# A change to a kernel

A Trainium2 kernel in Tile. Each change is traced through the code before it is run; then its result is given, and at the end why.

## The inputs

From the reference program:

~~~python
D_MODEL = 1024
BATCH = 1
SEQ = 1024
DEPTH = 1
N_MIXERS = 3
CONF_CONV_WIDTH = 31
POOL_WINDOWS = (2, 4, 8, 16)
POOL_GROUPS = len(POOL_WINDOWS)
POOL_GROUP_DIM = D_MODEL // POOL_GROUPS
SHORT_CONV_WIDTH = 3
FFN_CONV_WIDTH = 3
D_FF = 2816
RMS_EPS = 1e-6
LN_EPS = 1e-5
N_A = (DEPTH + N_MIXERS - 1) // N_MIXERS
N_B = (DEPTH + N_MIXERS - 2) // N_MIXERS
N_C = (DEPTH + N_MIXERS - 3) // N_MIXERS
GRID_W = 64
CTX_LEN = 256
D_HYENA = 512
HYENA_ORDER = 2
FILTER_EMB = 33
FILTER_WIDTH = 64
FILTER_TARGET = 1e-2
FAST_DECAY_PCT = 0.3
SLOW_DECAY_PCT = 1.5
N_HEADS = 4
HEAD_DIM = 64
D_ATTN = N_HEADS * 2 * HEAD_DIM
ROPE_BASE = 10000.0
Q_BLOCK = 128
D_FF_2 = ((8 * D_MODEL + 3 * 256 - 1) // (3 * 256)) * 256
EPS = 1e-6
OFF_Q = (HYENA_ORDER + 1) * D_HYENA
OFF_K = OFF_Q + D_ATTN
OFF_V = OFF_K + D_ATTN
OFF_G = OFF_V + D_ATTN
N_COLS = OFF_G + 2 * D_MODEL
_drawn_inputs = setup_inputs
def setup_inputs(seed=0):
    out = dict(first_inputs(seed))
    for name, value in second_inputs(seed + 1).items():
        if name != "x":
            out[name + "_2"] = value
    return out
def setup_inputs(seed=0):
    import zlib
    import numpy as np
    out = dict(_drawn_inputs(seed))
    spreads = {}
    factors = {'norm_pre_mix': 3.341,
     'norm_post_mix': 3.104,
     'norm_post_ffn': 3.889,
     'a_pw1_b': 7.538,
     'a_dw_b': 4.524,
     'a_ln_g': 2.956,
     'a_ln_b': 8.0,
     'a_pw2_b': 4.796,
     'f_dw_b': 6.905,
     'b_ada_2': 3.563,
     'g_mix_pre_2': 2.903,
     'g_mix_post_2': 4.299,
     'g_ffn_pre_2': 2.918,
     'g_ffn_post_2': 4.327,
     'hy_conv_b_2': 8.0,
     'hy_f_freq_2': 8.0,
     'lambda_q1_2': 4.681,
     'lambda_k1_2': 55.733,
     'att_subln_g_2': 36.738,
     'lambda_q2_2': 8.0,
     'lambda_k2_2': 8.0}
    for name, (base, spread) in spreads.items():
        noise = np.random.default_rng([zlib.crc32(name.encode()), seed]).standard_normal(out[name].shape)
        drawn = base * np.exp(spread * noise) if base else spread * noise
        out[name] = __import__('jax').numpy.asarray(drawn.astype(out[name].dtype))
    for name, factor in factors.items():
        out[name] = (out[name] * factor).astype(out[name].dtype)
    return out
~~~

## The kernel

This version passes the check below. Parts that the changes do not touch are left out, as marked.

~~~python
import math
from contextlib import ExitStack
import numpy as np
import concourse.bass as bass
import concourse.tile as tile
from concourse import mybir
from concourse.masks import make_identity
F32 = mybir.dt.float32
F32R = mybir.dt.float32r
AF = mybir.ActivationFunctionType
ALU = mybir.AluOpType
AX = mybir.AxisListType
P = 128
T = 1024
HT = 512
NM = 8
HALVES = (slice(0, HT), slice(HT, T))
VEC_PARTS = [
    ("npre", 8), ("npost", 8), ("npre_f", 8), ("npost_f", 8),
    ("pw1_b", 16), ("dw_w", 248), ("dw_b", 8), ("ln_g", 8), ("ln_b", 8), ("pw2_b", 8),
    ("fdw_w", 132), ("fdw_b", 44),
    ("gmixpre", 8), ("gmixpost", 8), ("gffnpre", 8), ("gffnpost", 8),
# ... lines 23 to 25 left out
VOFF = {}
NV = 0
# ... lines 28 to 30 left out
class Net:
    def __init__(self, tc, a, out, stop=None, dbg=None):
        self.tc, self.nc, self.a, self.out = tc, tc.nc, a, out
        self.stop, self.dbg = stop, dbg or {}
    def pool(self, ctx, name, bufs=1, space=None, side=None):
        kw = {} if space is None else {"space": space}
        if side:
            kw["side"] = side
        if space is not bass.MemoryType.DRAM:
            kw["reuse_waits"] = "tile"
        return ctx.enter_context(self.tc.tile_pool(name=name, bufs=bufs, **kw))
    def dump(self, name, tiles, w=T):
        if name in self.dbg:
            for m, t in enumerate(tiles):
                if t.dtype == F32R:
                    t = t.bitcast(F32)
                self.nc.sync.dma_start(self.dbg[name][m], t[:, t.shape[-1] - w :])
    def vec(self, name, j=0, n=1):
        o = VOFF[name] + j
        return self.vecs[:, o : o + n]
    def weight(self, src, name, where=None):
        nc, r = self.nc, self.ring
        raw = r.tile([P, T], F32, tag="wr", name=f"wr_{name}", bufs=self.ring_raw)
        nc.sync.dma_start(raw, src)
        if where is None:
            hi = r.tile([P, T], F32R, tag="wh", name=f"wh_{name}", bufs=self.ring_n)
            lo = r.tile([P, T], F32R, tag="wl", name=f"wl_{name}", bufs=self.ring_n)
        else:
            hi, lo = where(f"wh_{name}", F32R), where(f"wl_{name}", F32R)
        nc.scalar.copy(hi, raw)
        nc.gpsimd.tensor_tensor(out=lo, in0=raw, in1=hi.bitcast(F32), op=ALU.subtract)
        return hi, lo
    def mm3(self, ps, lh, ll, rh, rl, first, last):
        mm = self.nc.tensor.matmul
        mm(ps, lh, rh, start=first, stop=False)
        mm(ps, lh, rl, start=False, stop=False)
        mm(ps, ll, rh, start=False, stop=last)
    def gemm(self, ps, w, rhs, nk=8, koff=0):
        wh, wl = w
        for k in range(nk):
            c = slice((koff + k) * P, (koff + k + 1) * P)
            self.mm3(ps, wh[:, c], wl[:, c], rhs[0][k], rhs[1][k], k == 0, k == nk - 1)
    def sumsq(self, aps, name):
        nc = self.nc
        acc = self.small.tile([P, HT], F32, tag="ssq", name=f"ssq_{name}", bufs=2)
        for m, ap in enumerate(aps):
            if m == 0:
                nc.scalar.activation(acc, ap, AF.Square)
            else:
                sq = self.small.tile([P, HT], F32, tag="sq", name=f"sq_{name}_{m}", bufs=2)
                nc.scalar.activation(sq, ap, AF.Square)
                nc.vector.tensor_tensor(out=acc, in0=acc, in1=sq, op=ALU.add)
        return acc
    def rstd(self, acc, eps, name, inv_n=None, w=HT):
        nc, nb = self.nc, w // P
        ps = self.psm.tile([P, HT], F32, tag="st", name=f"st_{name}", bufs=2)
        ones = self.ones_d if inv_n is None else inv_n
        for j in range(nb):
            nc.tensor.matmul(ps[:, j : j + 1], acc[:, j * P : (j + 1) * P], ones[:, 0:1], start=True, stop=True)
        r = self.small.tile([P, nb], F32, tag="rst", name=f"rst_{name}", bufs=2)
        nc.vector.tensor_scalar(out=r, in0=ps[:, 0:nb], scalar1=eps, scalar2=None, op0=ALU.add)
        r2 = self.small.tile([P, nb], F32, tag="rst2", name=f"rst2_{name}", bufs=2)
        nc.gpsimd.tensor_tensor(out=r2, in0=r, in1=self.mhalf[:, 0:nb], op=ALU.pow)
        return self.bcast(r2, nb, name)
    def bcast(self, r, nb, name):
        nc = self.nc
        dg = self.small.tile([P, nb, P], F32, tag="diag", name=f"dg_{name}", bufs=1)
        nc.vector.tensor_tensor(
            out=dg, in0=self.ident.unsqueeze(1).broadcast_to([P, nb, P]),
            in1=r.unsqueeze(2).broadcast_to([P, nb, P]), op=ALU.mult,
        )
        pb = self.psm.tile([P, HT], F32, tag="st", name=f"stb_{name}", bufs=2)
        nc.tensor.matmul(pb[:, : nb * P], self.ones, dg.rearrange("p a b -> p (a b)"), start=True, stop=True)
        return pb
    def split(self, hi, lo, src, sh, lo_eng=None):
        nc = self.nc
        if sh is None:
            nc.scalar.copy(hi, src)
            (lo_eng or nc.vector).tensor_tensor(out=lo, in0=src, in1=hi.bitcast(F32), op=ALU.subtract)
        else:
            nc.scalar.activation(hi, src, AF.Identity, bias=sh, scale=1.0)
            nc.vector.scalar_tensor_tensor(out=lo, in0=src, scalar=sh, in1=hi.bitcast(F32), op0=ALU.add, op1=ALU.subtract)
    def pre_norm(self, x, A, sh, hs, H, name, w=HT):
        nc = self.nc
        r = self.rstd(self.sumsq([t[:, hs] for t in x], name), 1e-6, name)
        for m in range(NM):
            v = self.small.tile([P, HT], F32, tag="nv", name=f"nv_{name}_{m}", bufs=3)
            nc.vector.scalar_tensor_tensor(out=v, in0=x[m][:, hs], scalar=A[:, m : m + 1], in1=r, op0=ALU.mult, op1=ALU.mult)
            self.split(H[0][m][:, hs], H[1][m][:, hs], v, sh[:, m : m + 1])
    def post_norm(self, y, x, G, hs, name):
        nc = self.nc
        r = self.rstd(self.sumsq([t[:, hs] for t in y], name), 1e-6, name)
        for m in range(NM):
            v = self.small.tile([P, HT], F32, tag="nv", name=f"pv_{name}_{m}", bufs=3)
            nc.vector.scalar_tensor_tensor(out=v, in0=y[m][:, hs], scalar=G[:, m : m + 1], in1=r, op0=ALU.mult, op1=ALU.mult)
            nc.vector.tensor_tensor(out=x[m][:, hs], in0=x[m][:, hs], in1=v, op=ALU.add)
    def new_h(self, name):
        hh = [self.hp.tile([P, T], F32R, tag="hh", name=f"hh_{name}_{m}", bufs=NM) for m in range(NM)]
        hl = [self.hp.tile([P, T], F32R, tag="hl", name=f"hl_{name}_{m}", bufs=NM) for m in range(NM)]
        return hh, hl
    def half(self, H, hs):
        return [t[:, hs] for t in H[0]], [t[:, hs] for t in H[1]]
    def cond(self, name, new=None):
        nc = self.nc
        t = new(f"c_{name}") if new else self.gv.tile([P, T], F32, tag=f"c_{name}", name=f"c_{name}")
        nc.sync.dma_start(t, self.a[name].unsqueeze(0).broadcast_to([P, T]))
        nc.scalar.activation(t, t, AF.Silu)
        return t
    def gemv(self, wname, dst, c, js):
        for j in js:
            w = self.gv.tile([P, T], F32, tag="gw", name=f"gw_{wname}_{j}", bufs=2)
            self.nc.sync.dma_start(w, self.a[wname][j])
            self.dot(w, w, c, dst[:, j : j + 1])
    def vadd(self, dst, a, b):
        self.nc.vector.tensor_tensor(out=dst, in0=a, in1=b, op=ALU.add)
    def gain(self, dst, sc, g):
        self.nc.vector.scalar_tensor_tensor(out=dst, in0=sc, scalar=1.0, in1=g, op0=ALU.add, op1=ALU.mult)
    def run(self):
        with ExitStack() as ctx:
# ... lines 150 to 155 left out
            with ExitStack() as c:
# ... lines 157 to 162 left out
                with ExitStack() as c1:
                    H = self.mixer1(c1)
                if self.stop == "mixer1":
                    return
                with ExitStack() as c1:
                    H = self.ffn1(c1, H)
# ... lines 169 to 178 left out
            with ExitStack() as c:
# ... lines 180 to 185 left out
                with ExitStack() as c1:
                    H = self.mixer2(c1)
# ... lines 188 to 191 left out
    def setup(self, ctx):
        nc = self.nc
        cp = self.cp = self.pool(ctx, "const")
        self.vecs = cp.tile([P, NV], F32, tag="vecs", name="vecs")
        nc.sync.dma_start(self.vecs, self.a["vecs"])
        self.ident = cp.tile([P, P], F32, tag="ident", name="ident")
        make_identity(nc, self.ident)
        self.ones = cp.tile([P, P], F32, tag="ones", name="ones")
        nc.vector.memset(self.ones, 1.0)
        self.ones_d = cp.tile([P, P], F32, tag="onesd", name="ones_d")
        nc.vector.memset(self.ones_d, 1.0 / T)
        self.ones_h = cp.tile([P, 1], F32, tag="onesh", name="ones_h")
        nc.vector.memset(self.ones_h, 1.0 / P)
        self.mhalf = cp.tile([P, 8], F32, tag="mhalf", name="mhalf")
        nc.vector.memset(self.mhalf, -0.5)
        self.mod = cp.tile([P, 48], F32, tag="mod", name="mod")
        self.ada = cp.tile([P, 48], F32, tag="ada", name="ada")
        self.adac = cp.tile([P, 16], F32, tag="adac", name="adac")
        self.der = cp.tile([P, 9 * 8], F32, tag="der", name="der")
        dp = self.pool(ctx, "dram", space=bass.MemoryType.DRAM)
        d = lambda name, shape: dp.tile(shape, F32, tag=name, name=name)
# ... lines 213 to 227 left out
    def dv(self, i):
        return self.der[:, 8 * i : 8 * i + 8]
    def mixer1(self, ctx):
# ... lines 231 to 234 left out
        x = [pa.tile([P, T], F32, tag="A", name=f"x_{m}", bufs=NM) for m in range(NM)]
# ... lines 236 to 242 left out
        H = self.new_h("h1")
        for hi, hs in enumerate(HALVES):
            self.pre_norm(x, self.dv(0), mod[:, 0:8], hs, H, f"n1{hi}")
        self.dump("h1h", H[0])
        self.dump("h1l", H[1])
        u = [pb.tile([P, 32 + T], F32, tag="B", name=f"u_{m}", bufs=NM) for m in range(NM)]
        cv = [pa.tile([P, T], F32, tag="A", name=f"cv_{m}", bufs=NM) for m in range(NM)]
        for m in range(NM):
            nc.gpsimd.memset(u[m][:, 0:32], 0.0)
            wg = self.weight(a["pw1"][8 + m], f"pw1g{m}")
            wa = self.weight(a["pw1"][m], f"pw1a{m}")
            pg = self.psg.tile([P, T], F32, tag="mm", name=f"pg_{m}", bufs=2)
            pA = self.psg.tile([P, T], F32, tag="mm", name=f"pA_{m}", bufs=2)
            sg = pb.tile([P, T], F32, tag="sg", name=f"sg_{m}", bufs=2)
            for hs in HALVES:
                self.gemm(pg[:, hs], wg, self.half(H, hs))
                nc.scalar.activation(sg[:, hs], pg[:, hs], AF.Sigmoid, bias=self.vec("pw1_b", 8 + m), scale=1.0)
            for hs in HALVES:
                self.gemm(pA[:, hs], wa, self.half(H, hs))
# ... lines 262 to 270 left out
        H = self.new_h("h2")
        for hi, hs in enumerate(HALVES):
            self.layer_norm(cv, hs, H, f"ln{hi}")
        self.dump("h2h", H[0])
# ... lines 275 to 279 left out
        y = [pb.tile([P, 32 + T], F32, tag="B", name=f"y_{m}", bufs=NM)[:, 0:T] for m in range(NM)]
        x = [pa.tile([P, T], F32, tag="A", name=f"xr_{m}", bufs=NM) for m in range(NM)]
        for m in range(NM):
            nc.sync.dma_start(x[m], a["xT"][m])
        for hi, hs in enumerate(HALVES):
            for m in range(NM):
                w = self.weight(a["pw2"][m], f"pw2_{hi}_{m}")
                ps = self.psg.tile([P, HT], F32, tag="dn", name=f"py_{hi}_{m}", bufs=2)
                self.gemm(ps, w, self.half(H, hs))
                nc.scalar.activation(y[m][:, hs], ps, AF.Identity, bias=self.vec("pw2_b", m), scale=1.0)
        self.dump("y1", y)
        H = self.new_h("h3")
        for hi, hs in enumerate(HALVES):
            self.post_norm(y, x, self.dv(1), hs, f"r1{hi}")
            self.pre_norm(x, self.dv(2), mod[:, 24:32], hs, H, f"n2{hi}")
# ... lines 295 to 298 left out
        return H
    def conv31(self, acc, u, m, hs):
        nc = self.nc
        w = lambda k: self.vec("dw_w", m * 31 + k)
        src = lambda k: u[:, 2 + k + hs.start : 2 + k + hs.stop]
        nc.vector.tensor_scalar(out=acc[:, hs], in0=src(30), scalar1=w(30), scalar2=self.vec("dw_b", m), op0=ALU.mult, op1=ALU.add)
        for k in range(30):
            nc.vector.scalar_tensor_tensor(out=acc[:, hs], in0=src(k), scalar=w(k), in1=acc[:, hs], op0=ALU.mult, op1=ALU.add)
    def layer_norm(self, cv, hs, H, name):
        nc = self.nc
        pm = self.psm.tile([P, HT], F32, tag="st", name=f"mu_{name}", bufs=2)
        for m in range(NM):
            nc.tensor.matmul(pm, self.ones_d, cv[m][:, hs], start=m == 0, stop=m == NM - 1)
        for m in range(NM):
            nc.vector.tensor_tensor(out=cv[m][:, hs], in0=cv[m][:, hs], in1=pm, op=ALU.subtract)
        r = self.rstd(self.sumsq([t[:, hs] for t in cv], name), 1e-5, name)
        for m in range(NM):
            v = self.small.tile([P, HT], F32, tag="nv", name=f"lv_{name}_{m}", bufs=3)
            nc.vector.scalar_tensor_tensor(out=v, in0=cv[m][:, hs], scalar=self.vec("ln_g", m), in1=r, op0=ALU.mult, op1=ALU.mult)
            s = self.small.tile([P, HT], F32, tag="nv", name=f"ls_{name}_{m}", bufs=3)
            nc.scalar.activation(s, v, AF.Silu, bias=self.vec("ln_b", m), scale=1.0)
            self.split(H[0][m][:, hs], H[1][m][:, hs], s, None)
    def down(self, grp, G, Y, first, last, name):
        nc = self.nc
        wd = [self.weight(self.a[name][i], f"{name}{i}") for i in grp]
        order = [(hs, m) for hs in HALVES for m in range(NM)] if last else [(hs, m) for m in range(NM) for hs in HALVES]
        for hs, m in order:
            ps = self.psg.tile([P, HT], F32, tag="dn", name=f"pd_{name}_{grp[0]}_{m}_{hs.start}", bufs=2)
            c = slice(m * P, (m + 1) * P)
            for n, i in enumerate(grp):
                gh, gl = G[i]
                self.mm3(ps, wd[n][0][:, c], wd[n][1][:, c], gh[:, hs], gl[:, hs], n == 0, n == len(grp) - 1)
            if first:
                nc.scalar.copy(Y[m][:, hs], ps)
            else:
                nc.vector.tensor_tensor(out=Y[m][:, hs], in0=Y[m][:, hs], in1=ps, op=ALU.add)
    def ffn(self, up, dn, nf, Y, n=2, hook=None):
        groups = [list(range(i, min(i + n, nf))) for i in range(0, nf, n)]
        G = {}
        for gi, grp in enumerate(groups):
            for i in grp:
                if i not in G:
                    G[i] = up(i)
            if gi + 1 < len(groups):
                j = groups[gi + 1][0]
                G[j] = up(j)
            self.down(grp, G, Y, gi == 0, gi == len(groups) - 1, dn)
            for i in grp:
                del G[i]
            if hook:
                hook(gi)
    def ffn1(self, ctx, H):
# ... lines 351 to 353 left out
        NT = 14
        Y = [yp.tile([P, T], F32, tag="Y", name=f"y2_{m}", bufs=NM) for m in range(NM)]
        c2, cc = (self.cond(n, lambda m: tp.tile([P, T], F32, tag="T", name=m, bufs=NT)) for n in ("c2", "cctx"))
        def up(i):
            v = []
            for kind in range(2):
                ch = i + 22 * kind
                w = self.weight(a["up1"][ch], f"up1_{ch}")
                ps = self.psg.tile([P, T], F32, tag="mm", name=f"pu_{ch}", bufs=2)
                for hs in HALVES:
                    self.gemm(ps[:, hs], w, self.half(H, hs))
                t = tp.tile([P, T], F32, tag="T", name=f"fv_{ch}", bufs=NT)
                wv = lambda k: self.vec("fdw_w", 3 * ch + k)
                nc.scalar.activation(t, ps, AF.Identity, bias=self.vec("fdw_b", ch), scale=wv(2))
                for k in (1, 0):
                    s = 2 - k
                    nc.vector.scalar_tensor_tensor(
                        out=t[:, s:], in0=ps[:, : T - s], scalar=wv(k), in1=t[:, s:], op0=ALU.mult, op1=ALU.add)
                v.append(t)
            nc.scalar.activation(v[0], v[0], AF.Silu)
            nc.vector.tensor_tensor(out=v[1], in0=v[0], in1=v[1], op=ALU.mult)
            gh = tp.tile([P, T], F32R, tag="T", name=f"fgh_{i}", bufs=NT)
            gl = tp.tile([P, T], F32R, tag="T", name=f"fgl_{i}", bufs=NT)
            self.split(gh, gl, v[1], None)
            return gh, gl
        def hook(gi):
            js = range(6 * gi, min(6 * gi + 6, 48))
            for j in js:
                w = tp.tile([P, T], F32, tag="T", name=f"gwa_{j}", bufs=NT)
                nc.sync.dma_start(w, a["ada_w"][j])
                if j < 16:
                    jk = tp.tile([P, T], F32, tag="T", name=f"gja_{j}", bufs=NT)
                    self.dot(jk, w, cc, self.adac[:, j : j + 1])
                self.dot(w, w, c2, self.ada[:, j : j + 1])
# ... lines 388 to 396 left out
        x = [tp.tile([P, T], F32, tag="T", name=f"x2_{m}", bufs=NT) for m in range(NM)]
# ... lines 398 to 400 left out
        H = self.new_h("h4")
        for hi, hs in enumerate(HALVES):
            self.post_norm(Y, x, self.dv(3), hs, f"r2{hi}")
            self.pre_norm(x, self.dv(4), ada[:, 0:8], hs, H, f"n3{hi}")
        for m in range(NM):
# ... lines 406 to 411 left out
    def ffn2(self, ctx, H):
# ... lines 413 to 415 left out
        NT = 10
        Y = [yp.tile([P, T], F32, tag="Y", name=f"y4_{m}", bufs=NM) for m in range(NM)]
        def up(i):
            wg = self.weight(a["gate2"][i], f"g2_{i}")
            pg = self.psg.tile([P, T], F32, tag="mm", name=f"pg2_{i}", bufs=2)
            t = tp.tile([P, T], F32, tag="T", name=f"s2_{i}", bufs=NT)
            gh = tp.tile([P, T], F32R, tag="T", name=f"g2h_{i}", bufs=NT)
            gl = tp.tile([P, T], F32R, tag="T", name=f"g2l_{i}", bufs=NT)
# ... lines 424 to 427 left out
            pu = self.psg.tile([P, T], F32, tag="mm", name=f"pu2_{i}", bufs=2)
# ... lines 429 to 434 left out
        x = [tp.tile([P, T], F32, tag="T", name=f"x4_{m}", bufs=NT) for m in range(NM)]
        for m in range(NM):
            nc.sync.dma_start(x[m], self.d_x3[m])
        for hi, hs in enumerate(HALVES):
            self.post_norm(Y, x, self.dv(8), hs, f"r4{hi}")
            for m in range(NM):
                nc.sync.dma_start(self.out[m][:, hs], x[m][:, hs])
        self.dump("y4", Y)
    def dot(self, junk, w, c, dst):
        self.nc.vector.tensor_tensor_reduce(
            out=junk, in0=w, in1=c, op0=ALU.mult, op1=ALU.add, scale=1.0, scalar=0.0, accum_out=dst)
    def const_r(self, pool, src, shape, tag, name, bufs=1):
        t = pool.tile(shape, F32R, tag=tag, name=name, bufs=bufs)
        self.nc.gpsimd.dma_start(t, src)
        return t
    def sin(self, pool, ps, bias, freq, outs, name):
        nc = self.nc
        C = 12582912.0
        s = pool.tile([P, T], F32, tag="sn", name=f"sn_{name}")
        k = pool.tile([P, T], F32, tag="snk", name=f"snk_{name}")
# ... lines 455 to 462 left out
    def filters(self, ctx):
# ... lines 464 to 466 left out
        w1 = fp.tile([66, P], F32, tag="w1", name="hw1")
        nc.sync.dma_start(w1, a["hw1"])
        z = fp.tile([66, T], F32, tag="z", name="hz")
        nc.sync.dma_start(z, a["k_z"])
        w2 = fp.tile([P, P], F32, tag="w2", name="hw2")
        nc.sync.dma_start(w2, a["hw2"])
        h1 = fp.tile([P, T], F32, tag="h1", name="hh1")
        p1 = ps.tile([P, T], F32, tag="ml", name="p1")
# ... lines 475 to 477 left out
        p2 = ps.tile([P, T], F32, tag="ml", name="p2")
        for hs in HALVES:
            nc.tensor.matmul(p2[:, hs], w2, h1[:, hs], start=True, stop=True)
        hd = [fp.tile([65, T], F32, tag=f"hd{d}", name=f"hd{d}") for d in range(2)]
        for d in range(2):
            nc.gpsimd.memset(hd[d][64:65, :], 1.0)
        self.sin(fp, p2, self.vec("hb2"), self.vec("hfreq"), [(hd[0][0:64], slice(0, 64)), (hd[1][0:64], slice(64, P))], "2")
        w3 = fp.tile([65, 2048], F32, tag="w3", name="hw3")
        nc.sync.dma_start(w3, a["hw3"])
        delta = fp.tile([P, 512], F32, tag="delta", name="delta")
        nc.sync.dma_start(delta, a["k_delta"].unsqueeze(0).broadcast_to([P, 512]))
        tneg = fp.tile([P, 16], F32, tag="tneg", name="tneg")
        nc.sync.dma_start(tneg, a["k_tneg"])
        db = fp.tile([1, 1024], F32, tag="db", name="db")
        nc.sync.dma_start(db, a["hdb"].unsqueeze(0))
        f1 = self.const_r(fp, a["k_f1"], [P, 8, P], "f1", "f1")
        for n in range(2):
            for g in range(8):
                parts = []
                for d in range(2):
                    pf = ps.tile([P, 512], F32, tag="pf", name=f"pf_{n}_{g}_{d}", bufs=2)
                    lh = hd[d].rearrange("p (r g) -> p g r", g=8)[:, g]
                    nc.tensor.matmul(pf, lh, w3[:, n * 1024 + d * 512 : n * 1024 + d * 512 + 512], start=True, stop=True)
                    dec = fp.tile([P, 512], F32, tag="dec", name=f"dec_{n}_{g}_{d}", bufs=2)
                    nc.scalar.activation(dec, delta, AF.Exp, scale=tneg[:, d * 8 + g : d * 8 + g + 1])
                    f = fp.tile([P, 512], F32, tag="f", name=f"f_{n}_{g}_{d}", bufs=2)
                    nc.vector.tensor_tensor(out=f, in0=pf, in1=dec, op=ALU.mult)
                    if g == 0 and d == 0:
                        nc.vector.tensor_tensor(out=f[0:1], in0=f[0:1], in1=db[:, n * 512 : n * 512 + 512], op=ALU.add)
                    hi = fp.tile([P, 512], F32R, tag="fhi", name=f"fhi_{n}_{g}_{d}", bufs=4)
                    lo = fp.tile([P, 512], F32R, tag="flo", name=f"flo_{n}_{g}_{d}", bufs=4)
                    self.split(hi, lo, f, None, nc.gpsimd)
                    parts.append((hi, lo))
                for ri in range(2):
                    pr = ps.tile([P, 512], F32, tag="pr", name=f"pr_{n}_{g}_{ri}", bufs=2)
                    for d in range(2):
                        self.mm3(pr, f1[:, 4 * d + 2 * ri], f1[:, 4 * d + 2 * ri + 1], parts[d][0], parts[d][1], d == 0, d == 1)
                    ev = fp.tile([P, 512], F32, tag="fev", name=f"fev_{n}_{g}_{ri}", bufs=3)
                    nc.scalar.copy(ev, pr)
                    nc.sync.dma_start(self.d_fs[n][ri, 8 * g : 8 * g + 8].rearrange("b j c -> (b j) c"), ev)
        for n in range(2):
            for j in range(16):
                hi, lo = self.spec_in(fp, self.d_fs[n], j, f"f{n}_{j}", nc.gpsimd)
                f2 = self.const_r(fp, a["k_fg"][j][:, 0:2], [P, 2, P], "f2", f"f2_{n}_{j}", 3)
                pr = ps.tile([P, 512], F32, tag="pr", name=f"pq_{n}_{j}", bufs=2)
                self.mm3(pr, f2[:, 0], f2[:, 1], hi, lo, True, True)
                ev = fp.tile([P, 512], F32, tag="fev", name=f"fe2_{n}_{j}", bufs=3)
                nc.scalar.copy(ev, pr)
                nc.sync.dma_start(self.d_f[n][:, j], ev)
    def spec_in(self, pool, src, j, name, eng=None):
        nc = self.nc
        raw = pool.tile([P, 512], F32, tag="xr", name=f"xr_{name}", bufs=3)
        nc.sync.dma_start(raw, src.rearrange("r b j c -> (r b) j c")[:, j])
        return self.split_new(pool, raw, "x", name, eng)
    def split_new(self, pool, raw, tag, name, eng=None, bufs=2):
        w = raw.shape[-1]
        hi = pool.tile([P, w], F32R, tag=f"{tag}h", name=f"{tag}h_{name}", bufs=bufs)
        lo = pool.tile([P, w], F32R, tag=f"{tag}l", name=f"{tag}l_{name}", bufs=bufs)
        self.split(hi, lo, raw, None, eng)
        return hi, lo
    def hyena(self, hp):
# ... lines 539 to 541 left out
        tile_ = lambda tag, name, bufs, dt=F32: hp.tile([P, 512], dt, tag=tag, name=name, bufs=bufs)
        bank = lambda name: self.psm.tile([P, 512], F32, tag="st", name=name, bufs=2)
# ... lines 544 to 547 left out
        def forward(n, g, z):
            for ri in range(2):
                pr = bank(f"ps1_{n}_{g}_{ri}")
                self.mm3(pr, f1[:, 2 * ri], f1[:, 2 * ri + 1], z[0], z[1], True, True)
                ev = tile_("ev", f"ev_{n}_{g}_{ri}", 2)
                nc.scalar.copy(ev, pr)
                nc.sync.dma_start(rows(self.d_s[n], ri, g), ev)
        def spec_a(n, j):
            r = raw(f"xr_{n}_{j}", flat(self.d_s[n])[:, j])
            k = self.const_r(hp, a["k_fg"][j], [P, 6, P], "fg", f"fg_{n}_{j}", 2)
            fa = self.load(tile_("fa", f"fa_{n}_{j}", 2), self.d_f[n][:, j])
            fb = tile_("fb", f"fb_{n}_{j}", 2)
            nc.sync.dma_start(fb[0:64], self.d_f[n][64:128, j])
            nc.sync.dma_start(fb[64:128], self.d_f[n][0:64, j])
            return split(r, f"x{n}_{j}"), k, fa, fb
        def spec_b(n, j, st):
            (hi, lo), k, fa, fb = st
            pr = bank(f"ps2_{n}_{j}")
            self.mm3(pr, k[:, 0], k[:, 1], hi, lo, True, True)
            prods = []
            for q, ft in enumerate((fa, fb)):
                nc.vector.tensor_tensor(out=ft, in0=pr, in1=ft, op=ALU.mult)
                prods.append(self.split_new(hp, ft, f"p{q}", f"{n}_{j}", nc.gpsimd if q else None, bufs=1))
            return prods, k
        def spec_c(n, j, st):
            prods, k = st
            pw = bank(f"pw_{n}_{j}")
            for q in range(2):
                self.mm3(pw, k[:, 2 + 2 * q], k[:, 3 + 2 * q], prods[q][0], prods[q][1], q == 0, q == 1)
            ev = tile_("ev", f"evw_{n}_{j}", 2)
            nc.scalar.copy(ev, pw)
            nc.sync.dma_start(flat(self.d_w[n])[:, j], ev)
        def inv_a(n, g):
            w = [split(raw(f"wr_{n}_{g}_{ri}", rows(self.d_w[n], ri, g)), f"w{n}_{g}_{ri}", nc.gpsimd if ri else None) for ri in range(2)]
            return w, raw(f"xt_{n}_{g}", self.d_xt[n][g])
        def inv_b(n, g, st):
            w, t = st
            py = bank(f"py_{n}_{g}")
            for ri in range(2):
                self.mm3(py, g1[:, 2 * ri], g1[:, 2 * ri + 1], w[ri][0], w[ri][1], ri == 0, ri == 1)
            nc.vector.tensor_tensor(out=t, in0=py, in1=t, op=ALU.mult)
            return split(t, f"z{n + 1}_{g}") if n == 0 else t
        def inv_c(n, g, t):
            if n == 0:
                forward(1, g, t)
                return
            pt = bank(f"pt_{g}")
            for c in range(4):
                nc.tensor.transpose(pt[:, c * P : (c + 1) * P], t[:, c * P : (c + 1) * P], self.ident)
            ev = tile_("ev", f"evz_{g}", 2)
            nc.scalar.copy(ev, pt)
            nc.sync.dma_start(
                self.d_z2[:, :, g * P : (g + 1) * P].rearrange("m p r -> p m r"), ev.rearrange("p (m r) -> p m r", m=4))
        def pipe(n, count, first, second, third):
            q1 = q2 = None
            for i in range(count + 2):
                if i >= 2:
                    third(n, i - 2, q2)
                if 1 <= i <= count:
                    q2 = second(n, i - 1, q1)
                if i < count:
                    q1 = first(n, i)
                yield
        start = lambda n, g: split(raw(f"zin_{g}", self.d_zt[g]), f"z0_{g}")
        yield from pipe(0, 8, start, lambda n, g, z: z, forward)
        for n in range(2):
            yield from pipe(n, 16, spec_a, spec_b, spec_c)
            yield from pipe(n, 8, inv_a, inv_b, inv_c)
    def load(self, t, src):
        self.nc.sync.dma_start(t, src)
        return t
    def context(self, tp, NT):
        nc, a = self.nc, self.a
        C = 256
        tiles = lambda name, dt: [tp.tile([P, 4, C], dt, tag="T", name=f"{name}_{i}", bufs=NT) for i in range(2)]
# ... lines 623 to 625 left out
        at = lambda t, m: t[m // 4][:, m % 4]
        acc = self.small.tile([P, HT], F32, tag="ssq", name="ssq_c", bufs=2)
        for m in range(NM):
            if m == 0:
                nc.scalar.activation(acc[:, :C], at(cx, m), AF.Square)
            else:
                sq = self.small.tile([P, HT], F32, tag="sq", name=f"sq_c_{m}", bufs=2)
                nc.scalar.activation(sq[:, :C], at(cx, m), AF.Square)
                nc.vector.tensor_tensor(out=acc[:, :C], in0=acc[:, :C], in1=sq[:, :C], op=ALU.add)
        r = self.rstd(acc, 1e-6, "ctx", w=C)
        ch, cl = tiles("chh", F32R), tiles("chl", F32R)
        for m in range(NM):
            v = self.small.tile([P, HT], F32, tag="nv", name=f"nv_c_{m}", bufs=3)
# ... lines 639 to 641 left out
        for h in range(4):
            w = self.weight(a["win"][16 + h], f"wkc{h}")
            pc = self.psg.tile([P, HT], F32, tag="dn", name=f"pkc_{h}", bufs=2)
            self.gemm(pc[:, :C], w, cH)
            t = self.small.tile([P, HT], F32, tag="nv", name=f"tkc_{h}", bufs=3)
            nc.scalar.copy(t[:, :C], pc[:, :C])
            nc.sync.dma_start(self.d_k[h][:, T : T + C], t[:, :C])
        ps = [self.psg.tile([P, HT], F32, tag="dn", name=f"pvc_{t}", bufs=2) for t in range(2)]
        for i in range(4):
            wh, wl = self.weight(a["wv"][i], f"wvc{i}")
            for t in range(2):
                ts = slice(t * P, (t + 1) * P)
                for q in range(2):
                    k = 2 * i + q
                    c = slice(q * 512, q * 512 + 512)
                    self.mm3(ps[t], cH[0][k][:, ts], cH[1][k][:, ts], wh[:, c], wl[:, c], k == 0, k == NM - 1)
        for t in range(2):
            v = self.small.tile([P, HT], F32, tag="nv", name=f"tvc_{t}", bufs=3)
            nc.scalar.copy(v, ps[t])
            nc.sync.dma_start(self.d_v[8 + t], v)
    def project(self, ctx, H):
# ... lines 663 to 666 left out
        NT = 6
        new = lambda name, dt=F32: tp.tile([P, T], dt, tag="T", name=name, bufs=NT)
        conv = self.hyena(hp)
        def columns(ch, name, each=None):
            w = self.weight(a["win"][ch], f"w{name}")
            ps = self.psg.tile([P, T], F32, tag="mm", name=f"p{name}", bufs=2)
            for hs in HALVES:
                self.gemm(ps[:, hs], w, self.half(H, hs))
                if each:
                    each(ps, hs)
                if ch >= 5:
                    next(conv, None)
            return ps
        for ch in range(12):
            ps = columns(ch, f"hy{ch}")
            t = new(f"hu_{ch}")
            wv = lambda k: self.vec("hyc_w", 3 * ch + k)
            nc.scalar.activation(t, ps, AF.Identity, bias=self.vec("hyc_b", ch), scale=wv(1))
            nc.vector.scalar_tensor_tensor(out=t[:, 1:], in0=ps[:, : T - 1], scalar=wv(0), in1=t[:, 1:], op0=ALU.mult, op1=ALU.add)
            nc.vector.scalar_tensor_tensor(out=t[:, : T - 1], in0=ps[:, 1:], scalar=wv(2), in1=t[:, : T - 1], op0=ALU.mult, op1=ALU.add)
# ... lines 687 to 689 left out
            for g4 in range(2):
                pt = self.psg.tile([P, HT], F32, tag="dn", name=f"pht_{ch}_{g4}", bufs=2)
# ... lines 692 to 695 left out
            nc.sync.dma_start(dst[:, :, cb * P : (cb + 1) * P].rearrange("g p c -> p g c"), o.rearrange("p (g c) -> p g c", g=8))
        wv = [self.weight(a["wv"][i], f"wv{i}", new if i == 3 else None) for i in range(4)]
        for t in range(8):
            ps = self.psg.tile([P, HT], F32, tag="dn", name=f"pv_{t}", bufs=2)
            ts = slice(t * P, (t + 1) * P)
            for k in range(NM):
                c = slice((k % 2) * 512, (k % 2) * 512 + 512)
                self.mm3(ps, H[0][k][:, ts], H[1][k][:, ts], wv[k // 2][0][:, c], wv[k // 2][1][:, c], k == 0, k == NM - 1)
            v = new(f"v_{t}")
            nc.scalar.copy(v[:, :HT], ps)
            nc.sync.dma_start(self.d_v[t], v[:, :HT])
            next(conv, None)
        cos = self.load(xp.tile([P, T], F32, tag="cos", name="cos"), a["k_cos"])
        sin = self.load(xp.tile([P, T], F32, tag="sin", name="sin"), a["k_sin"])
        for kind, base, dst in (("q", 12, self.d_q), ("k", 16, self.d_k)):
            for h in range(4):
# ... lines 712 to 715 left out
                nc.vector.tensor_tensor(out=t, in0=t, in1=cos, op=ALU.mult)
                nc.gpsimd.tensor_tensor(out=s, in0=s, in1=sin, op=ALU.mult)
                nc.vector.tensor_tensor(out=t, in0=t, in1=s, op=ALU.add)
                nc.sync.dma_start(dst[h][:, 0:T], t)
# ... lines 720 to 723 left out
        for _ in conv:
            pass
    def attention(self, ctx):
        nc, a = self.nc, self.a
        NK = 1280
        KC = 10
        SC = 0.125
        qp = self.pool(ctx, "attq")
        ep = self.pool(ctx, "atte")
        sp = self.small = self.pool(ctx, "atts")
        pss = self.pool(ctx, "attps", space=bass.MemoryType.PSUM)
        psm = self.psm = self.pool(ctx, "attpt", space=bass.MemoryType.PSUM)
        V = [[], []]
        for t in range(KC):
            raw = sp.tile([P, HT], F32, tag="vr", name=f"vr_{t}", bufs=3)
            nc.sync.dma_start(raw, self.d_v[t])
            hi, lo = (qp.tile([P, HT], F32R, tag=f"v{q}", name=f"v{q}_{t}", bufs=KC) for q in "hl")
            self.split(hi, lo, raw, None, nc.gpsimd)
            V[0].append(hi), V[1].append(lo)
        lams = sp.tile([P, 4, 64], F32, tag="lams", name="lams")
        for i, n in enumerate(("lq1", "lk1", "lq2", "lk2")):
            nc.sync.dma_start(lams[:, i], a[n].unsqueeze(0).broadcast_to([P, 64]))
        lv = sp.tile([P, 4], F32, tag="lv", name="lv")
# ... lines 747 to 749 left out
        nlam = sp.tile([P, 1], F32, tag="nlam", name="nlam")
# ... lines 751 to 753 left out
        sub = sp.tile([P, 1], F32, tag="sub", name="sub")
        nc.vector.tensor_scalar(out=sub, in0=self.vec("subln"), scalar1=1.0 - lam_init, scalar2=None, op0=ALU.mult)
        def heads(h):
            Q, Kh, Kl = [], [], []
            for i in range(2):
                rows = slice(64 * i, 64 * i + 64)
                qr = qp.tile([P, T], F32, tag="qr", name=f"qr_{h}_{i}", bufs=1)
                kr = qp.tile([P, NK], F32, tag="kr", name=f"kr_{h}_{i}", bufs=1)
                for b in range(2):
                    nc.sync.dma_start(qr[64 * b : 64 * b + 64], self.d_q[h][rows])
                    nc.sync.dma_start(kr[64 * b : 64 * b + 64], self.d_k[h][rows])
                q = qp.tile([P, T], F32R, tag="q", name=f"q_{h}_{i}", bufs=3)
                nc.scalar.copy(q, qr)
                nc.vector.tensor_tensor(out=q[64:128], in0=qr[64:128], in1=q[64:128].bitcast(F32), op=ALU.subtract)
                kh = qp.tile([P, NK], F32R, tag="kh", name=f"kh_{h}_{i}", bufs=3)
                nc.scalar.copy(kh, kr)
                kl = qp.tile([P, NK], F32R, tag="kl", name=f"kl_{h}_{i}", bufs=3)
                nc.gpsimd.tensor_tensor(out=kl, in0=kr, in1=kh.bitcast(F32), op=ALU.subtract)
                Q.append(q), Kh.append(kh), Kl.append(kl)
            return Q, Kh, Kl
        def scores(u, qkk, r0):
            Q, Kh, Kl = qkk
            qs = slice(u % 8 * P, u % 8 * P + P)
            e, s = [], sp.tile([P, 8], F32, tag="s", name=f"s_{u}", bufs=4)
            for i in range(2):
                S = pss.tile([P, NK], F32, tag="S", name=f"S_{u}_{i}", bufs=2)
                for n0 in range(0, NK, 512):
                    ns = slice(n0, min(n0 + 512, NK))
                    nc.tensor.matmul(S[:, ns], Q[i][:, qs], Kh[i][:, ns], start=True, stop=False)
                    nc.tensor.matmul(S[:, ns], Q[i][:, qs], Kl[i][:, ns], start=False, stop=True)
                mx, nb = s[:, 3 * i : 3 * i + 1], s[:, 3 * i + 1 : 3 * i + 2]
                nc.vector.reduce_max(out=mx, in_=S, axis=AX.X)
                nc.vector.tensor_scalar(out=nb, in0=mx, scalar1=-SC, scalar2=None, op0=ALU.mult)
                t = ep.tile([P, NK], F32, tag="e", name=f"e_{u}_{i}", bufs=5)
                nc.scalar.activation(t, S, AF.Exp, bias=nb, scale=SC, accum_out=s[:, 3 * i + 2 : 3 * i + 3])
                e.append(t)
            nc.vector.reciprocal(s[:, 6:7], s[:, 5:6])
            nc.vector.reciprocal(r0[:, u % 4 : u % 4 + 1], s[:, 2:3])
            nc.vector.scalar_tensor_tensor(out=s[:, 7:8], in0=s[:, 6:7], scalar=s[:, 2:3], in1=nlam, op0=ALU.mult, op1=ALU.mult)
            if u % 2:
                nc.gpsimd.tensor_scalar(out=e[1], in0=e[1], scalar1=s[:, 7:8], scalar2=None, op0=ALU.mult)
                nc.gpsimd.tensor_tensor(out=e[0], in0=e[0], in1=e[1], op=ALU.add)
            else:
                nc.vector.scalar_tensor_tensor(out=e[0], in0=e[1], scalar=s[:, 7:8], in1=e[0], op0=ALU.mult, op1=ALU.add)
            return e[0]
        def turn(u, e, ah, al):
            o = u % 4 * P
            for k0 in range(0, KC, 4):
                n = min(4, KC - k0)
                pt = psm.tile([P, HT], F32, tag="st", name=f"pt_{u}_{k0}", bufs=2)
                for k in range(n):
                    nc.tensor.transpose(pt[:, k * P : (k + 1) * P], e[:, (k0 + k) * P : (k0 + k + 1) * P], self.ident)
                src = pt[:, : n * P].rearrange("p (k q) -> p k q", k=n)
                dh, dl = (x[:, k0 : k0 + n, o : o + P] for x in (ah, al))
                nc.scalar.copy(dh, src)
                nc.vector.tensor_tensor(out=dl, in0=src, in1=dh.bitcast(F32), op=ALU.subtract)
        def values(h, qh, ah, al, r0):
            po = psm.tile([P, HT], F32, tag="st", name=f"po_{h}_{qh}", bufs=2)
            vc = slice(h * P, h * P + P)
            for k in range(KC):
                self.mm3(po, V[0][k][:, vc], V[1][k][:, vc], ah[:, k], al[:, k], k == 0, k == KC - 1)
            o = sp.tile([P, HT], F32, tag="o", name=f"o_{h}_{qh}", bufs=2)
            nc.scalar.copy(o, po)
            rb = self.bcast(r0, 4, f"r0_{h}_{qh}")
            nc.vector.tensor_tensor(out=o, in0=o, in1=rb, op=ALU.mult)
            sq = sp.tile([P, HT], F32, tag="sq", name=f"osq_{h}_{qh}", bufs=1)
            nc.scalar.activation(sq, o, AF.Square)
            r = self.rstd(sq, 1e-6, f"on_{h}_{qh}", inv_n=self.ones_h)
            nc.vector.scalar_tensor_tensor(out=o, in0=o, scalar=sub, in1=r, op0=ALU.mult, op1=ALU.mult)
            nc.sync.dma_start(self.d_on[h][:, qh * HT : (qh + 1) * HT], o)
        U, LAG = 32, 1
        work, grp, qkk = {}, {}, {}
        for u in range(U + LAG + 1):
            if u < U:
                h = u // 8
                if u % 8 == 0:
                    qkk[h] = heads(h)
                if u % 4 == 0:
                    ah, al = (ep.tile([P, KC, HT], F32R, tag=f"a{q}", name=f"a{q}_{u}", bufs=1) for q in "hl")
                    grp[u // 4] = ah, al, sp.tile([P, 4], F32, tag="r0", name=f"r0_{u}", bufs=2)
                work[u] = scores(u, qkk[h], grp[u // 4][2])
            w = u - LAG
            if 0 <= w < U:
                turn(w, work.pop(w), *grp[w // 4][:2])
            if 0 <= w < U and w % 4 == 3:
                values(w // 8, w // 4 % 2, *grp.pop(w // 4))
    def mixer2(self, ctx):
        nc, a = self.nc, self.a
        zp = self.pool(ctx, "mxz")
        tp = self.pool(ctx, "mxt")
        NT = 6
        zz = []
        for nm, src in (("z", self.d_z2), ("o", self.d_on)):
            hs_, ls_ = [], []
            for c in range(4):
                raw = tp.tile([P, T], F32, tag="T", name=f"{nm}r_{c}", bufs=NT)
                nc.sync.dma_start(raw, src[c])
                hi = zp.tile([P, T], F32R, tag="zh", name=f"{nm}h_{c}", bufs=8)
                lo = zp.tile([P, T], F32R, tag="zl", name=f"{nm}l_{c}", bufs=8)
                view = raw.rearrange("p (g r) -> p r g", g=8) if nm == "z" else raw
                shape = (lambda t: t.rearrange("p (r g) -> p r g", g=8)) if nm == "z" else (lambda t: t)
                self.split(shape(hi), shape(lo), view, None)
                hs_.append(hi), ls_.append(lo)
            zz.append((hs_, ls_))
        M = self.new_h("mx")
        for mm in range(4):
            ws = [self.weight(a[n][mm], f"{n}{mm}") for n in ("hyup", "attup")]
            for q in range(2):
                m = 2 * mm + q
                g = []
                for b in range(2):
                    t = tp.tile([P, T], F32, tag="T", name=f"g_{m}_{b}", bufs=NT)
                    nc.sync.dma_start(t, self.d_gate[8 * b + m])
                    g.append(t)
                for b in range(2):
                    ps = self.psg.tile([P, T], F32, tag="mm", name=f"pm_{m}_{b}", bufs=2)
                    for hs in HALVES:
                        self.gemm(ps[:, hs], ws[b], self.half(zz[b], hs), 4, 4 * q)
                        nc.vector.tensor_tensor(out=g[b][:, hs], in0=g[b][:, hs], in1=ps[:, hs], op=ALU.mult)
                for hs in HALVES:
                    nc.gpsimd.tensor_tensor(out=g[0][:, hs], in0=g[0][:, hs], in1=g[1][:, hs], op=ALU.add)
                    self.split(M[0][m][:, hs], M[1][m][:, hs], g[0][:, hs], None)
        self.dump("mxh", M[0])
        y = [zp.tile([P, T], F32, tag="zh", name=f"y3_{m}", bufs=8) for m in range(NM)]
        x = [zp.tile([P, T], F32, tag="zl", name=f"x3_{m}", bufs=8) for m in range(NM)]
        for m in range(NM):
            nc.sync.dma_start(x[m], self.d_x2[m])
        for hi, hs in enumerate(HALVES):
            for m in range(NM):
                w = self.weight(a["wout"][m], f"wout_{hi}_{m}")
                ps = self.psg.tile([P, HT], F32, tag="dn", name=f"py3_{hi}_{m}", bufs=2)
                self.gemm(ps, w, self.half(M, hs))
                nc.scalar.copy(y[m][:, hs], ps)
        self.dump("y3", y)
        H = self.new_h("h5")
        for hi, hs in enumerate(HALVES):
            self.post_norm(y, x, self.dv(6), hs, f"r3{hi}")
            self.pre_norm(x, self.dv(7), self.ada[:, 24:32], hs, H, f"n4{hi}")
        for m in range(NM):
            nc.sync.dma_start(self.d_x3[m], x[m])
        self.dump("x3", x)
        self.dump("h5h", H[0])
        self.dump("h5l", H[1])
        return H
def _cols(v):
    return np.ascontiguousarray(np.asarray(v).reshape(-1, P).T)
def _wchunks(w):
    k, m = w.shape
    return np.ascontiguousarray(w.reshape(k // P, P, m // P, P).transpose(2, 1, 0, 3)).reshape(m // P, P, k)
def _taps(w):
    k, c = w.shape
    return np.ascontiguousarray(w.reshape(k, c // P, P).transpose(2, 1, 0)).reshape(P, -1)
# ... lines 906 to 951 left out
def _parts(m):
    def rnd(v):
        f, e = np.frexp(v)
        return np.ldexp(np.round(f * 4096.0), e - 12)
    hi = rnd(m)
    return hi.astype(np.float32), rnd(m - hi).astype(np.float32)
def constants():
    pi = math.pi
    o = {}
    L = T
# ... lines 962 to 973 left out
    A, J = np.arange(16)[:, None], np.arange(16)[None]
# ... lines 975 to 980 left out
    for d in range(2):
        for m in (re, im):
            s = np.where(np.arange(16) % 2 == 1, -1.0, 1.0) if d else np.ones(16)
            blocks += list(_parts(exp1(m * s[None])))
    o["k_f1"] = np.ascontiguousarray(np.stack(blocks, axis=1))
# ... lines 986 to 992 left out
    for j in range(16):
        f, ga, gb = np.zeros((P, P)), np.zeros((P, P)), np.zeros((P, P))
        if j:
# ... lines 996 to 999 left out
            gb[:, :64], gb[:, 64:] = np.concatenate([-s.T] * 2), np.concatenate([c.T] * 2)
        else:
            t0, t16 = 2 * pi * ((B * 32 * R) % 2048) / 2048, 2 * pi * ((B * (16 + 32 * R)) % 2048) / 2048
            f[:64, :32], f[:64, 64:96] = np.cos(t0), -np.sin(t0)
# ... lines 1004 to 1016 left out
    pos = np.stack([np.arange(L) // 64, np.arange(L) % 64]).astype(np.float64)
    ang = pos[:, None, None, :] * inv[None, None, :, None] * np.ones((1, 2, 1, 1))
    sgn = np.array([-1.0, 1.0])[None, :, None, None]
    o["k_cos"] = np.tile(np.cos(ang).reshape(64, L), (2, 1)).astype(np.float32)
    o["k_sin"] = np.tile((sgn * np.sin(ang)).reshape(64, L), (2, 1)).astype(np.float32)
    return o
def kernel(**inputs):
    import concourse.bacc as _bacc
    from concourse.bass_utils import run_bass_kernel_spmd as _run
    nc = _bacc.Bacc("TRN2", target_bir_lowering=False, num_devices=1)
    ins = layouts(inputs)
    aps = {k: nc.dram_tensor(f"in_{k}", v.shape, mybir.dt.from_np(v.dtype), kind="ExternalInput").ap() for k, v in ins.items()}
    out = nc.dram_tensor("out_0", (NM, P, T), F32, kind="ExternalOutput").ap()
    with tile.TileContext(nc) as tc:
        Net(tc, aps, out).run()
    r = _run(nc, [{f"in_{k}": v for k, v in ins.items()}], core_ids=[0])
    got = np.asarray(r.results[0]["out_0"]).reshape(T, T)
    return np.ascontiguousarray(got.T)[None]
~~~

## The check

Each version is built for the chip and then run in the instruction-level simulator with its race detector on. The run must end, and the outputs must be finite and agree with the reference within bounds. A version can fail by a data race, a semaphore race, a deadlock, NaN or inf, wrong values, a read of memory that it has not written, or a refusal by the build. The simulator fills memory that was never written with NaN and refuses most reads of bytes that still belong to an earlier tile. Tile gives a tile its slot at its first write; tiles of one tag take their slots in the order in which the code first writes them, while other ready work may be reordered; a deadlock over slots is found when the kernel is built.

## Change 1, to the kernel above

~~~diff
--- before.py
+++ after.py
@@ -81,17 +81,18 @@
                 nc.scalar.activation(sq, ap, AF.Square)
                 nc.vector.tensor_tensor(out=acc, in0=acc, in1=sq, op=ALU.add)
         return acc
-    def rstd(self, acc, eps, name, inv_n=None, w=HT):
+    def rstd(self, acc, eps, name, w=HT):
+        return self.bcast(self.rstd_tok(acc, eps, name, self.ones_d, w), w // P, name)
+    def rstd_tok(self, acc, eps, name, ones, w=HT):
         nc, nb = self.nc, w // P
         ps = self.psm.tile([P, HT], F32, tag="st", name=f"st_{name}", bufs=2)
-        ones = self.ones_d if inv_n is None else inv_n
         for j in range(nb):
             nc.tensor.matmul(ps[:, j : j + 1], acc[:, j * P : (j + 1) * P], ones[:, 0:1], start=True, stop=True)
         r = self.small.tile([P, nb], F32, tag="rst", name=f"rst_{name}", bufs=2)
         nc.vector.tensor_scalar(out=r, in0=ps[:, 0:nb], scalar1=eps, scalar2=None, op0=ALU.add)
         r2 = self.small.tile([P, nb], F32, tag="rst2", name=f"rst2_{name}", bufs=2)
         nc.gpsimd.tensor_tensor(out=r2, in0=r, in1=self.mhalf[:, 0:nb], op=ALU.pow)
-        return self.bcast(r2, nb, name)
+        return r2
     def bcast(self, r, nb, name):
         nc = self.nc
         dg = self.small.tile([P, nb, P], F32, tag="diag", name=f"dg_{name}", bufs=1)
@@ -791,7 +792,7 @@
             nc.vector.reciprocal(r0[:, u % 4 : u % 4 + 1], s[:, 2:3])
             nc.vector.scalar_tensor_tensor(out=s[:, 7:8], in0=s[:, 6:7], scalar=s[:, 2:3], in1=nlam, op0=ALU.mult, op1=ALU.mult)
             if u % 2:
-                nc.gpsimd.tensor_scalar(out=e[1], in0=e[1], scalar1=s[:, 7:8], scalar2=None, op0=ALU.mult)
+                nc.scalar.activation(e[1], e[1], AF.Copy, scale=s[:, 7:8])
                 nc.gpsimd.tensor_tensor(out=e[0], in0=e[0], in1=e[1], op=ALU.add)
             else:
                 nc.vector.scalar_tensor_tensor(out=e[0], in0=e[1], scalar=s[:, 7:8], in1=e[0], op0=ALU.mult, op1=ALU.add)
@@ -804,39 +805,47 @@
                 for k in range(n):
                     nc.tensor.transpose(pt[:, k * P : (k + 1) * P], e[:, (k0 + k) * P : (k0 + k + 1) * P], self.ident)
                 src = pt[:, : n * P].rearrange("p (k q) -> p k q", k=n)
-                dh, dl = (x[:, k0 : k0 + n, o : o + P] for x in (ah, al))
+                dh, dl = (x[k0 // 4][:, :, o : o + P] for x in (ah, al))
                 nc.scalar.copy(dh, src)
                 nc.vector.tensor_tensor(out=dl, in0=src, in1=dh.bitcast(F32), op=ALU.subtract)
         def values(h, qh, ah, al, r0):
             po = psm.tile([P, HT], F32, tag="st", name=f"po_{h}_{qh}", bufs=2)
             vc = slice(h * P, h * P + P)
             for k in range(KC):
-                self.mm3(po, V[0][k][:, vc], V[1][k][:, vc], ah[:, k], al[:, k], k == 0, k == KC - 1)
+                self.mm3(po, V[0][k][:, vc], V[1][k][:, vc], ah[k // 4][:, k % 4], al[k // 4][:, k % 4], k == 0, k == KC - 1)
             o = sp.tile([P, HT], F32, tag="o", name=f"o_{h}_{qh}", bufs=2)
             nc.scalar.copy(o, po)
+            yield
             rb = self.bcast(r0, 4, f"r0_{h}_{qh}")
             nc.vector.tensor_tensor(out=o, in0=o, in1=rb, op=ALU.mult)
             sq = sp.tile([P, HT], F32, tag="sq", name=f"osq_{h}_{qh}", bufs=1)
             nc.scalar.activation(sq, o, AF.Square)
-            r = self.rstd(sq, 1e-6, f"on_{h}_{qh}", inv_n=self.ones_h)
+            yield
+            r2 = self.rstd_tok(sq, 1e-6, f"on_{h}_{qh}", self.ones_h)
+            yield
+            r = self.bcast(r2, 4, f"on_{h}_{qh}")
             nc.vector.scalar_tensor_tensor(out=o, in0=o, scalar=sub, in1=r, op0=ALU.mult, op1=ALU.mult)
             nc.sync.dma_start(self.d_on[h][:, qh * HT : (qh + 1) * HT], o)
-        U, LAG = 32, 1
-        work, grp, qkk = {}, {}, {}
-        for u in range(U + LAG + 1):
+        U = 32
+        work, grp, qkk, late = {}, {}, {}, []
+        for u in range(U + 6):
             if u < U:
                 h = u // 8
                 if u % 8 == 0:
                     qkk[h] = heads(h)
                 if u % 4 == 0:
-                    ah, al = (ep.tile([P, KC, HT], F32R, tag=f"a{q}", name=f"a{q}_{u}", bufs=1) for q in "hl")
-                    grp[u // 4] = ah, al, sp.tile([P, 4], F32, tag="r0", name=f"r0_{u}", bufs=2)
+                    ah, al = (
+                        [ep.tile([P, n, HT], F32R, tag=f"a{q}{i}", name=f"a{q}{i}_{u}", bufs=1 if i else 2) for i, n in enumerate((4, 4, 2))]
+                        for q in "hl")
+                    grp[u // 4] = ah, al, sp.tile([P, 4], F32, tag="r0", name=f"r0_{u}", bufs=3)
                 work[u] = scores(u, qkk[h], grp[u // 4][2])
-            w = u - LAG
+            w = u - 1
             if 0 <= w < U:
                 turn(w, work.pop(w), *grp[w // 4][:2])
+            for g in late:
+                next(g, None)
             if 0 <= w < U and w % 4 == 3:
-                values(w // 8, w // 4 % 2, *grp.pop(w // 4))
+                late.append(values(w // 8, w // 4 % 2, *grp.pop(w // 4)))
     def mixer2(self, ctx):
         nc, a = self.nc, self.a
         zp = self.pool(ctx, "mxz")
~~~

### Trace

1. The diff in order.
 - `rstd`: drops `inv_n`; becomes `bcast(rstd_tok(...), w // P, name)`. `rstd_tok` keeps the `st` PSUM tile and tags `rst`, `rst2`, and returns `r2`.
 - `scores`: for odd u, `e[1]` is scaled on ScalarE by `s[:, 7:8]` instead of on GpSimd.
 - `turn`: `dh, dl` index `x[k0 // 4][:, :, o : o + P]`, so `ah`, `al` are lists of three tiles.
 - `values`: a generator with three `yield`s; reads `ah[k // 4][:, k % 4]`.
 - Main loop: range(38), list `late`, tags `ah0..ah2`, `al0..al2` of widths 4, 4, 2, with `bufs=1 if i else 2`; `r0` has bufs=3; `next` runs after `turn`, and `append` after `next`.

2. `rstd` callers. `pre_norm`, `post_norm` and `layer_norm` pass three arguments, giving nb = 512 // 128 = 4. `context` passes `w=C`, nb = 2, ones `self.ones_d`. The only printed caller with `inv_n` was in `values`, now `rstd_tok(sq, 1e-6, ..., self.ones_h)`; `ones_h` is [128,1] and `ones[:, 0:1]` fits. The instructions and their order for the old callers are the same.

3. ScalarE scale. `nc.scalar.activation(e[1], e[1], AF.Copy, scale=s[:, 7:8])`: does ScalarE take a [P,1] scale? The Trainium skill's page "ScalarE: Activation LUTs" states that scale and bias may be per-partition pointer operands. All operands are in SBUF. `s[:, 7:8]` is written by VectorE's `scalar_tensor_tensor` just before, and `e[1]` by the Exp; the neighbours touching these tiles are ordered by tracked dependencies through tiles `s` and `e`. The following GpSimd add reads `e[1]` after it. Values match the removed multiply. Closed by tile tracking of named tiles.

4. Indexing in `turn`. k0 = 0: n = 4, tile 0 is [P,4,512], slice gives [P,4,128]. k0 = 4: tile 1, same. k0 = 8: n = 2, tile 2 is [P,2,512], slice [P,2,128]. `src` is [P,n,128]. In `values`, k = 0..3 reads tile 0, 4..7 tile 1, 8 and 9 tile 2 at indices 0, 1. Shapes agree, and four turns at o = 0, 128, 256, 384 fill each row.

5. Space. Each of h and l grows from 10·2048 = 20480 to (8+4+2)·2048 = 28672 bytes. Attention: qp 40960 + 4096 + 5120 + 12288 + 30720 = 93184; ep 25600 + 57344 = 82944; sp about 15400 (vr 6144, lams 1024, o 4096, sq 2048, diag 2048) plus small tiles. About 191500 of about 212,800 bytes, before `const`. What is printed of `const` is a few KiB. The remaining margin is well beyond 5 KiB on printed lines; `run` is partly left out.

6. Loop by hand, first trips.
 - u=0: group 0 tiles named; `scores(0)`.
 - u=1..3: `scores(u)`, `turn(u-1)`. `turn(0)` takes first slots: ah0, ah1, ah2 and al0, al1, al2 for group 0.
 - u=4: group 1 tiles named, unwritten; `scores(4)`; w=3, `turn(3)` completes group 0; `late` is empty; `late.append(values(0, 0, ...))`. Creating the generator issues nothing.
 - u=5: `scores(5)`; w=4, `turn(4)` writes into group 1; only then `next(g)` issues the `po_0_0` matmuls that read group 0.
 Before the change, `values` ran inside trip u=4, ahead of `turn(4)`.

7. Question: can `turn(4)` obtain its slots at u=5? Tile 0 has bufs=2, so group 1's `ah0_4` and `al0_4` get the second slot. For k0 = 4, `nc.scalar.copy(dh, src)` is the first write of `ah1_4`, bufs=1. That slot belongs to `ah1_0`, whose release needs all its accessors, among them the `values(0)` matmuls for k = 4..7, which the code issues later. The same holds for `ah2_4` against k = 8, 9, and for `al1`, `al2`.

8. Could the scheduler run the `values(0)` matmuls first, as ready work? They write `po`, from `psm.tile(..., tag="st", bufs=2)`. First writes of tag `st` follow code order: `pt_4_0`, `pt_4_4`, `pt_4_8`, `po_0_0`.
 - Say `pt_4_0` is in bank slot A. It is copied to `ah0_4` and `al0_4` and released.
 - `pt_4_4` is in slot B. Its readers, `nc.scalar.copy(dh, src)` and the subtract, need the slots of `ah1_4`, `al1_4`. It stays held.
 - `pt_4_8` takes slot A. Its readers need `ah2_4`, `al2_4`. It stays held.
 - `po_0_0` needs A or B. Neither is released.
 The cycle: `po_0_0` waits for the release of `pt_4_4` or `pt_4_8`; those wait for their copies; the copies wait for `ah1_0` or `ah2_0` to be released; that waits for the `po_0_0` matmuls, all ten k steps accumulating into `po_0_0`.

9. Could another slot break it? Swapping A and B changes nothing, since two held tiles fill two slots. A third buffer for `st` does not exist: `S` takes 5120 bytes = 3 banks × 2 = 6, plus 2 for `st` makes 8 banks. Out-of-order first writing of `po_0_0` before `pt_4_4` is excluded by the tag rule. The cycle therefore holds on every schedule.

10. Remaining places.
 - `r0` bufs=3: group 0 is read at u=6, while group 3 first writes at u=12, so no conflict.
 - `o` bufs=2: group 0's last use is at u=8; group 1's tile is first written at u=9, taking no held slot.
 - `sq` bufs=1 and `diag` bufs=1: each use closes before the next is written in code order.
 - Drain: group 7 is appended at u=32 and its four stages run at u=33, 34, 35, 36, inside range(38). `d_on` is fully written. Middle group 3 is appended at u=16 and staged 17..20, after `turn(16)`, with the same cycle as group 0.

11. Weighing. The ScalarE scale, indices, drain and space raise no fault on printed lines. The slot cycle at u=5 is certain and is met while slots are assigned, before any value is computed. Forecast: the build finds a deadlock between the single-buffered `ah1`/`ah2`/`al1`/`al2` slots and the two `st` PSUM slots.

Verdict before the run: it deadlocks (chance of passing: 4 in 100).

### Result

The version deadlocked.

~~~text
DeadlockException: Deadlock detected!
Tile ah1_4_13949 (needed by I-14041, InstTensorCopy from kernel.py::809) is waiting for a slot of tag 'ah1' of pool 'atte' (bufs=1); all of that tag's slots are held by ah1_0_13775.
Tile po_0_0_14048 (needed by I-14049, InstMatmult from kernel.py::65) is waiting for a slot of tag 'st' of pool 'attpt' (bufs=2); all of that tag's slots are held by pt_4_4_14036, pt_4_8_14043.
Tile ah2_4_13950 (needed by I-14046, InstTensorCopy from kernel.py::809) is waiting for a slot of tag 'ah2' of pool 'atte' (bufs=1); all of that tag's slots are held by ah2_0_13776.
Tile e_9_1_14296 (needed by I-14297, InstActivation from kernel.py::789) is waiting for a slot of tag 'e' of pool 'atte' (bufs=5); all of that tag's slots are held by e_5_0_14011, e_6_0_14091, e_7_0_14144, e_8_0_14233, e_9_0_14285.
Tile S_10_1_14367 (needed by I-14368, InstMatmult from kernel.py::783) is waiting for a slot of tag 'S' of pool 'attps' (bufs=2); all of that tag's slots are held by S_10_0_14356, S_9_1_14287.
Tile q_2_1_14731 (needed by I-14732, InstTensorCopy from kernel.py::767) is waiting for a slot of tag 'q' of pool 'attq' (bufs=3); all of that tag's slots are held by q_1_0_14196, q_1_1_14209, q_2_0_14718.
Tile qr_3_0_15234 (needed by I-15236, InstDMACopy from kernel.py::764) is waiting for a slot of tag 'qr' of pool 'attq' (bufs=1); all of that tag's slots are held by qr_2_1_14725.
Tile kr_3_0_15235 (needed by I-15237, InstDMACopy from kernel.py::765) is waiting for a slot of tag 'kr' of pool 'attq' (bufs=1); all of that tag's slots are held by kr_2_1_14726.
Tile kh_2_1_14734 (needed by I-14735, InstTensorCopy from kernel.py::770) is waiting for a slot of tag 'kh' of pool 'attq' (bufs=3); all of that tag's slots are held by kh_1_0_14199, kh_1_1_14212, kh_2_0_14721.
If the tiles on a line above must be live at the same time, raise bufs= for their tag or give some of them another tag.
  line 1039, in kernel: with tile.TileContext(nc) as tc:
~~~

## Trying a fix

Steps 6 to 9 found this fault. The message confirms them: `ah1_4` and `ah2_4` wait for `ah1_0` and `ah2_0`, while `po_0_0`, whose matmuls would release those, waits for `st` slots held by `pt_4_4` and `pt_4_8`. Issuing `next(g, None)` before `turn` removes the cycle.

~~~diff
--- before.py
+++ after.py
@@ -840,9 +840,9 @@
                     grp[u // 4] = ah, al, sp.tile([P, 4], F32, tag="r0", name=f"r0_{u}", bufs=3)
                 work[u] = scores(u, qkk[h], grp[u // 4][2])
+            for g in late:
+                next(g, None)
             w = u - 1
             if 0 <= w < U:
                 turn(w, work.pop(w), *grp[w // 4][:2])
-            for g in late:
-                next(g, None)
             if 0 <= w < U and w % 4 == 3:
                 late.append(values(w // 8, w // 4 % 2, *grp.pop(w // 4)))
~~~

At u=5 `po_0_0` now precedes `pt_4_0`, so it needs only banks that `turn(3)` releases, and its matmuls free `ah1_0` and `ah2_0` before `turn(4)` needs them. The stages still run at u=5 to 8, the drain at u=33 to 36. `r0`, `o`, `sq` and `diag` keep enough slots. The remaining risk is SBUF space: 16384 bytes more than before, against pools in left-out lines of `run`, though step 5 leaves about 21 KB before `const`. Chance of passing: 91 in 100.

The patched version passed the check.

The run confirms that the patch cures the fault for the check; it was not run on a chip. The deferred stages, the ScalarE scale and the three-tile lists all stay. The patch gives up issuing `turn` ahead of the deferred stages in the same trip. The space risk named in the forecast did not appear; it rested on left-out lines of `run`. No other printed place shows the same slip.

## Why change 1 failed

The case rests on the check's rule that tiles of one tag are first written in the order of the code. That a slot stays held until its tile's readers have run is not in that text, but the message is evidence for it.

Before the change, `ah` and `al` were single-buffered too. `values` then ran eagerly inside the trip that completed its group, so its reads were issued before the next group's first write.

On a chip. The build stops while the instructions are being ordered, so no program exists and nothing reaches a chip.

The trace in hindsight. The forecast was right. Steps 6 to 8 decided it, and they hold. The patched version keeps the ScalarE scale, the three-tile lists and the staged generator, so its pass settles the doubts on legality, space, `r0`, `o` and the drain for the check. Step 5 rested partly on left-out lines of `run`. The message does not name `al1` and `al2`. That part of the cycle rests on the code: the subtract that first writes them reads `dh`, which the held copy has not written, and their old tiles are read by the same `po_0_0` matmuls.

To carry over. When a consumer is deferred into a generator, find the trip in which its reads are actually issued, and check that no later group's first write, which must wait for that consumer to release a slot of its tag, is issued earlier while tiles that wait on it fill slots that the consumer also needs. Here the tags had one buffer and the filled slots were the two of `st` in PSUM.
